# A change to a kernel

A Trainium2 kernel in raw Bass. Each change is traced through the code before it is run; then its result is given, and at the end why.

## The inputs

From the reference program:

~~~python
D_MODEL = 1024
BATCH = 1
SEQ = 256
DEPTH = 1
DEC_BATCH = 8
DEC_SEQ = 4
PAST_LEN = 256
PAGE_SIZE = 128
HEAD_DIM = 64
N_HEADS_MOBA = D_MODEL // (2 * HEAD_DIM)
N_HEADS_WIN = D_MODEL // (2 * HEAD_DIM)
MOBA_BLOCK = 256
MOBA_TOPK = 3
Q_CHUNK = 128
WIN_PATTERNS = ((128, 1), (512, 4), (2048, 16))
WIN_MAX = 2048
BAND_Q = 128
N_EXPERTS = 32
TOP_K = 4
D_EXPERT = D_MODEL
SWIGLU_LIMIT = 7.0
SWIGLU_ALPHA = 1.702
LN_EPS = 1e-5
RMS_EPS = 1e-6
ATTN_SCALE = HEAD_DIM ** -0.5
DN_ALPHA = (2 * DEPTH) ** 0.25
DN_BETA = (8 * DEPTH) ** -0.25
kernel_name = 'hybrid_moba_longnet_moe_step'
~~~

The reference program's inputs, by name, type and shape:

~~~text
x_prompt: float32 [1, 256, 1024]
x_sample: float32 [8, 4, 1024]
cache_k_moba: float32 [1, 20, 128, 8, 64]
cache_v_moba: float32 [1, 20, 128, 8, 64]
state_k_win: float32 [1, 8, 256, 8, 64]
state_v_win: float32 [1, 8, 256, 8, 64]
page_table: int32 [8, 2]
w_in: float32 [1, 1024, 3072]
gn_moba: float32 [1, 512]
gn_win: float32 [1, 512]
w_out: float32 [1, 1024, 1024]
ln1_g: float32 [1, 1024]
ln1_b: float32 [1, 1024]
w_router: float32 [1, 1024, 32]
b_router: float32 [1, 32]
w_gate_up: float32 [1, 32, 1024, 2048]
b_gate_up: float32 [1, 32, 2048]
w_down: float32 [1, 32, 1024, 1024]
b_down: float32 [1, 32, 1024]
ln2_g: float32 [1, 1024]
ln2_b: float32 [1, 1024]
~~~

## The kernel

This version passes the check below. Parts that the changes do not touch are left out, as marked.

~~~python
from contextlib import ExitStack
import numpy as np
import concourse.bass as bass
from concourse import mybir
F32 = mybir.dt.float32
I32 = mybir.dt.int32
U32 = mybir.dt.uint32
ALU = mybir.AluOpType
ACT = mybir.ActivationFunctionType
AXX = mybir.AxisListType.X
D = 1024
KC = D // 128
SEQ = 256
DB, DS = 8, 4
NS = DB * DS
T = SEQ + NS
TILES = ((0, 128), (128, 128), (256, NS))
H, HD = 8, 64
# ... lines 19 to 27 left out
SCALE = HD ** -0.5
LN_EPS, RMS_EPS = 1e-5, 1e-6
# ... lines 30 to 41 left out
A_DIST, A_MASK, A_SAMP = 0, 384, 384 * 3
SW = PAST + NS
A_END = A_SAMP + 4 * SW
def multiplicity(d):
    return sum((d % dil == 0) & (d <= win) for win, dil in PATTERNS)
def seen(d, group):
    n = (d >= 0) * (multiplicity(d) if group else 1)
    return np.where(n > 0, np.log(np.maximum(n, 1)), NEG).astype(np.float32)
def constant_tables():
    keep = np.zeros((128, C_END), np.float32)
    p = np.arange(128)
    keep[:, C_ID:C_ID + 128] = np.eye(128)
    keep[:, C_TRI:C_TRI + 128] = p[:, None] < p[None, :]
    keep[:, C_ONE:C_ONE + 128] = 1
    keep[:, C_IOTA:C_SEL] = np.arange(CHUNKS * SLOTS)
    for n in range(4):
        for e in range(2):
# ... lines 59 to 66 stand in the diff
        att[:, A_MASK + 384 * g:A_MASK + 384 * (g + 1)] = seen(d, g)
    b, h, q = p // NS, p // DS % H, p % DS
    for g in range(2):
        for quad in range(2):
            t = PAST + q[:, None]
            key = np.concatenate([np.arange(PAST), PAST + np.arange(NS) % DS])[None, :]
            dist = t - key
            s = seen(dist, g) - np.array(SLOPES)[h][:, None] * dist
            other = np.arange(NS)[None, :] // DS != 4 * quad + b[:, None]
            s[:, PAST:][other] = NEG
            at = A_SAMP + (2 * g + quad) * SW
            att[:, at:at + SW] = np.maximum(s, NEG)
    return keep, att
# ... lines 80 to 82 left out
    def on(self, ins, by=1):
# ... lines 84 to 86 left out
def build_layer(nc, x_prompt, x_sample, cache_k, cache_v, state_k, state_v, page_table, w_in, gn_moba,
                gn_win, w_out, ln1_g, ln1_b, w_router, b_router, w_gate_up, b_gate_up, w_down, b_down,
                ln2_g, ln2_b, keep_table, att_table,
# ... lines 90 to 93 left out
    def place(name, shape, at=None, dt=F32):
        size = 4 * int(np.prod(shape[1:]))
        if at is None:
            at = cursor[0]
            cursor[0] += size + (-size) % 32
        assert at + size <= nc.sbuf_usable_end, (name, at + size - nc.sbuf_usable_end)
        return nc.alloc_sbuf_tensor_at(name, shape, dt, offset=at)
# ... lines 101 to 107 left out
    outT = place("outT", [128, KC, T], at=acc_at)
    otS = place("otS", [128, 4, HD], at=acc_at + 9216)
# ... lines 110 to 120 left out
    share_at = cursor[0]
# ... lines 122 to 131 left out
    share_end = cursor[0]
    ring_at = cursor[0]
    ring = [place(f"ring{s}", [128, 4096]) for s in range(RING)]
    top_at = cursor[0]
    xtok = place("xtok", [128, D])
    ln_gs, ln_bs = place("ln_gs", [128, 256]), place("ln_bs", [128, 256])
    wrt = place("wrt", [128, KC, E], at=share_at)
    brt = place("brt", [128, E], at=share_at + 1024)
    mask3 = place("mask3", [128, 3, E], at=share_at + 1152)
    lg = place("lg", [128, 3, E], at=share_at + 1536)
# ... lines 142 to 148 stand in the diff
    headS = place("headS", [128, 2, 384])
    headPT = [place(f"headPT{i}", [128, 2, 384]) for i in range(2)]
    kstage = [None, place("kstage1", [128, G])]
    assert cursor[0] <= share_end
    bdn = place("bdn", [E, D], at=ybuf_at)
    combT = place("combT", [E, T], at=spread_at)
    at = [ring_at + 16384 * n for n in range(RING)]
    vring = [place("vring0", [128, 4, 2, G], at=at[0])] * 3 + [place("vring3", [128, 4, 2, G], at=at[5])]
    kT = [place(f"kT{m}", [128, 4, PAST], at=(at[6] + 24576 if m < 2 else at[1] - 8192) + 4096 * m) for m in range(KTURNED)]
    xT = place("xT", [128, KC, T], at=at[2])
    headPT.append(place("headPT2", [128, 2, 384], at=at[2] + 9216))
    sampPT = place("sampPT", [128, 2, 3, 128], at=at[2] + 12288)
    square = place("square", [128, SEQ], at=at[2] + 15360)
    qkT = place("qkT", [128, 16, T], at=at[3])
    vtok = place("vtok", [128, 3, 2, G], at=at[3] + 18432)
    kstage[0] = place("kstage0", [128, G], at=at[3] + 30720)
    kring = place("kring", [128, KRING, 2, G], at=at[5])
# ... lines 166 to 172 stand in the diff
    sampP = place("sampP", [128, SW])
    bank = [nc.alloc_psum_tensor(f"bank{i}", [128, 512], F32) for i in range(8)]
    names = """ident_in consts_in x_in0 x_in1 x_in2 pages_in w_in_landed0 w_in_landed1 w_in_landed2 wout_in0 wout_in1
# ... lines 176 to 182 stand in the diff
        hx_ready hx_last hx_turned hxT_ready routed logits_used expo_ready masks_ready
        weights_ready counted comb_turned combT_ready spread_down route_ready unit0 unit1 unit2 unit3 unit4
        unit5 unit6 unit7 unit_used first_in att_in blk_in gn_in bias_in bias_used picked gathered xtok_ready
        slots_turned xg_ready
        gate_up_done clipped sigmoided act_ready act_turned actT_ready pickw_turned spread_ready down_done
        y_ready mixed added y_varied y_rooted y_scaled y_centred y_gained hx_gained y_normed y_done y_moments y_shared
        sums_whole copies_out
        results_out dve_done pool_done dve_moe pass_added""".split()
    names += [f"half_in{u}" for u in range(10)]
    sems = {n: nc.alloc_semaphore(n) for n in names}
    S = type("Semaphores", (), sems)
# ... lines 194 to 220 left out
    def s_(c, n=1, rows=slice(0, 128)):
# ... lines 222 to 230 left out
    MSQ = {12: 0, 14: 1, 16: 2, 18: 3, 23: 4, 25: 5, 26: 6, 27: 7}
# ... lines 232 to 245 left out
    def mix_bank(n):
        return 6 if n in (5, 7) else 4
    def earlier_in_bank(n):
        return max([p for p in range(n) if mix_bank(p) == mix_bank(n)], default=None)
# ... lines 250 to 255 left out
    def pair_of(p):
        return slice(2 * p, 2 * p + 2) if isinstance(p, int) else bass.ds(p * 2, 2)
# ... lines 258 to 268 left out
    def further_passes(eng, more, none, first=lambda: None, last=lambda: None, otherwise=lambda: None):
# ... lines 270 to 289 left out
    def _(sp):
        for t, (t0, n) in enumerate(TILES):
            src = xp[t0:t0 + n, :] if t < 2 else xs
            sp.dma_start(hx[0:n, t, :], src).then_inc(x_in[t], 16)
# ... lines 294 to 301 left out
        def load_keys(m, ap_of, dst, sem):
            g, quad, b4 = key_jobs[m]
            b = 4 * quad + b4
# ... lines 305 to 322 left out
        def load_wout(quarter):
            c = slice(2 * quarter, 2 * quarter + 2)
# ... lines 325 to 334 left out
        for slot in range(1, SLOTS_P):
# ... lines 336 to 346 left out
        def load_unit(p, odd, u, to=None, sem=None):
            slot = slot_of(odd, u)
            dst = (ring[slot] if to is None else to)[:, :].rearrange("p (e n) -> p e n", e=2)
            if u < 8:
                src = w_gate_up[0, pair_of(p), 128 * u:128 * u + 128, :].rearrange("e p n -> p e n")
            else:
                v = 256 * (u - 8)
                src = w_down[0, pair_of(p), v:v + 256, :].rearrange("e (p c) n -> p e (c n)", c=2)
            sp.dma_start(dst, src).then_inc(unit_in[slot] if sem is None else sem, 16)
        def load_last_pair():
            p, m = PAIRS - 1, PAIRS // 2 - 1
            for u in range(8):
                unit_free(m, 1, u)
                dst = ring[slot_of(1, u)][:, :].rearrange("p (e k n) -> p e k n", e=2, k=2)
                k, c = 256 * (u % 4), slice(D * (u // 4), D * (u // 4) + D)
# ... lines 362 to 368 left out
            src = w_down[0, pair_of(p), 768:1024, :].rearrange("e (p c) n -> p e c n", c=2)
            for c in range(2):
                sp.dma_start(dst[:, :, c, :], src[:, :, c, :]).then_inc(half_in[8 + c], 16)
            sp.sem_inc(unit_in[slot_of(1, UNITS - 1)], 16)
        def load_bias(p):
            src = b_gate_up[0, pair_of(p), :].rearrange("e (n c) -> e n c", c=512)
            for n in range(4):
                sp.dma_start(bias_rows[32 * n:32 * n + 2, :], src[:, n, :]).then_inc(S.bias_in, 16)
# ... lines 377 to 390 left out
        sp.wait_ge(S.head_mixed, 5)
# ... lines 392 to 394 left out
        sp.wait_ge(S.head_mixed, 8)
        sp.dma_start(bdn[:, :], b_down[0]).then_inc(S.bdn_in, 16)
        sp.wait_ge(S.msq_done, 8)
# ... lines 398 to 411 left out
        for q in range(4):
            r, c = slice(NS * q, NS * q + NS), slice(256 * q, 256 * q + 256)
# ... lines 414 to 458 left out
        def store_half(t, half):
            c = slice(512 * half, 512 * half + 512)
# ... lines 461 to 476 left out
    def _(pool):
        state_rows = iter([(b, *sd) for b in range(DB) for sd in ((state_k, k_win_s), (state_v, v_win_s))])
        def copy_state(n):
            for _ in range(n):
                b, src, dst = next(state_rows)
                pool.dma_start(dst[0, b, 0:PAST].rearrange("s h d -> s (h d)"),
                               src[0, b].rearrange("s h d -> s (h d)")).then_inc(S.copies_out, 16)
        def block_queries(g):
            pool.wait_ge(S.proj_copied, copied_at(slot_of_tile(g, 0, 3)))
            for j in range(4):
                for half in range(2):
                    r = slice(64 * half, 64 * half + 64)
                    nc.gpsimd.tensor_copy(
                        qblk[r, g, :, j, 8 * j + 4 * half:8 * j + 4 * half + 4],
                        qkT[r, 8 * g + j, SEQ:T].rearrange("p (b q) -> p b q", b=DB)).then_inc(S.qblk_ready, 1)
# ... lines 492 to 531 left out
        def add_bias(x, t, gained, done, nth):
            n = TILES[t][1]
            for half in range(2):
                c = slice(512 * half, 512 * half + 512)
                pool.wait_ge(gained, 2 * nth + half + 1)
                nc.gpsimd.tensor_tensor(x[0:n, t, c], x[0:n, t, c], ln_b[0:n, c], ALU.add).then_inc(done, 1)
        pool.wait_ge(S.ln1_in, 32)
        for nth in range(2):
            add_bias(hx, ORDER[nth], S.hx_gained, S.hx_ready, nth)
# ... lines 541 to 543 left out
    def _(pe):
        def turn(out, in_):
            return nc.tensor.transpose(out, in_, ident[0:in_.shape[0], 0:in_.shape[0]])
        pe.wait_ge(S.ident_in, 16)
        for t, (t0, n) in enumerate(TILES):
            pe.wait_ge(x_in[t], 16)
            for k in range(KC):
                ins = turn(bank[k][:, t0:t0 + n], hx[0:n, t, 128 * k:128 * k + 128])
                if t == 2:
                    ins.then_inc(S.x_turned, 1)
        def project(slot):
# ... lines 555 to 566 left out
                                           start=(k == 0), stop=(k == KC - 1))
                else:
                    ins = nc.tensor.matmul(out[:, 0:256], xT[:, k, 128 * c:128 * c + 128], w[:, k, :],
                                           start=(k == 0), stop=(k == KC - 1))
            if kind == 2 and half == 1 and c == 1:
                for k in range(KC):
                    for n, blk in enumerate((b - 1, b)):
                        ins = nc.tensor.matmul(out[NS * n:NS * n + NS, 256:512], xT[:, k, SEQ:T], wblk[:, blk % 3, k, :],
                                               start=(k == 0), stop=(k == KC - 1), tile_position=(0, NS * n))
            ins.then_inc(S.projected, 1)
# ... lines 577 to 585 stand in the diff
            if n:
                pe.wait_ge(S.probs_copied, 2 * n)
            for part in range(2):
                for r in range(2):
                    rows = slice(64 * r, 64 * r + 64)
                    q, k = qkT[rows, 8 * g + j, :], qkT[rows, 8 * g + 4 + j, :]
                    if part == 0:
                        nc.tensor.matmul(bank[2 + r][:, 0:256], q[:, 128:256], k[:, 0:256], start=True, stop=True)
                    else:
                        nc.tensor.matmul(bank[2 + r][:, 256:384], q[:, 0:128], k[:, 0:128], start=True,
                                         stop=True).then_inc(S.head_scored, 1)
        def turn_rows(i, slot):
# ... lines 598 to 603 left out
            if i == 3:
                pe.wait_ge(S.samp_taken, 3)
            for j in range(4):
                ins = turn(bank[5][0:rows, 128 * j:128 * j + 128], qkT[:, 8 * g + 4 + j, t0:t0 + rows])
            ins.then_inc(S.kv_turned, 1)
        def turn_keys(m, slot):
            pe.wait_ge(k_landed[m % KRING], 32 * (m // KRING + 1))
            for c in range(2):
# ... lines 612 to 615 left out
                for j in range(4):
                    ins = turn(bank[5 + c][:, 128 * j:128 * j + 128], kring[:, m % KRING, c, 128 * j:128 * j + 128])
                ins.then_inc(S.keys_turned, 1)
        def samp_scores(q):
            g, quad = divmod(q, 2)
            if q == 1:
                pe.wait_ge(S.samp_copied, 2)
            if q == 2:
                pe.wait_ge(S.samp_taken, 2)
# ... lines 625 to 630 left out
            for part in range(2):
                for j in range(4):
                    for b4 in range(4):
                        out = bank[7][32 * b4:32 * b4 + 32, 0:PAST] if part == 0 else bank[7][32 * b4:32 * b4 + 32, PAST:SW]
                        k = kT[(4 * q + b4) % KTURNED][:, j, :] if part == 0 else qkT[:, 8 * g + 4 + j, SEQ:T]
                        ins = nc.tensor.matmul(out, qblk[:, g, 4 * quad + b4, j, :], k, start=(j == 0), stop=(j == 3),
                                               tile_position=(0, 32 * b4))
            ins.then_inc(S.samp_scored, 1)
        def samp_turn(q):
            pe.wait_ge(S.samp_scaled, q + 1)
            turn(bank[7][:, 0:128], sampP[:, 0:128])
            turn(bank[7][:, 128:256], sampP[:, 128:256])
            turn(bank[7][0:NS, 256:384], sampP[:, 256:SW]).then_inc(S.samp_turned, 1)
        def samp_mix(q):
# ... lines 645 to 648 left out
            if q == 1:
                pe.wait_ge(S.samp_taken, 1)
# ... lines 651 to 654 left out
            for c in range(3):
                for b4 in range(4):
                    p = slice(32 * b4, 32 * b4 + 32)
                    lhs = sampPT[:, q % 2, c, p] if c < 2 else sampPT[0:NS, q % 2, 2, p]
                    rhs = vring[q][:, b4, c, :] if c < 2 else vtok[0:NS, 2, g, :]
                    ins = nc.tensor.matmul(out[p, :], lhs, rhs, start=(c == 0), stop=(c == 2),
                                           tile_position=(0, 32 * b4))
            ins.then_inc(S.samp_mixed, 1)
        def head_turn(n):
            for r in range(2):
                pe.wait_ge(S.head_scaled, 2 * n + r + 1)
                for c, at in enumerate((256, 0, 128)):
                    ins = turn(bank[2 + r][:, 128 * c:128 * c + 128], headS[:, r, at:at + 128])
                ins.then_inc(S.probs_turned, 1)
        def head_mix(n):
            g, j = divmod(n, 4)
            pe.wait_ge(S.probs_copied, 2 * n + 2)
            pe.wait_ge(S.vtok_ready, 6 * g + (2 if j < 2 else 4))
            p = earlier_in_bank(n)
            if p is not None:
                pe.wait_ge(S.msq_taken, p + 1)
# ... lines 676 to 682 stand in the diff
                    v = vtok[:, part, g, 64 * (2 * j + r):64 * (2 * j + r) + 64]
                    rows = slice(64 * r, 64 * r + 64)
                    if part == 0:
                        nc.tensor.matmul(out[rows, 0:256], v, P[:, r, 0:256], start=True, stop=False)
                    else:
                        ins = nc.tensor.matmul(out[rows, 128:256], v, P[:, r, 256:384], start=False, stop=True)
# ... lines 689 to 696 stand in the diff
            t0, rows = TILES[t]
            kw = {"tile_position": (0, NS * half)} if t == 2 else {}
            return nc.tensor.matmul(out_bank(t, half), outT[:, k, t0:t0 + rows], wout[:, k, 512 * half:512 * half + 512],
                                    start=(k == 0), stop=(k == KC - 1), **kw)
        def out_first(t, ks):
            for k in ks:
                for half in range(2):
# ... lines 704 to 710 stand in the diff
            if step == 25:
# ... lines 712 to 723 stand in the diff
            if slot < SLOTS_P:
                project(slot)
            else:
                out_part(slot)
# ... lines 728 to 734 stand in the diff
            if slot in KROWS:
                turn_rows(KROWS[slot], slot)
            if slot in KEY:
                turn_keys(KEY[slot], slot)
            if slot in SAMP_SCORE:
                samp_scores(SAMP_SCORE[slot])
            if slot in SAMP_TURN:
                samp_turn(SAMP_TURN[slot])
            if slot in SAMP_MIX:
                samp_mix(SAMP_MIX[slot])
            if slot in TURN:
# ... lines 746 to 753 stand in the diff
            for a in range(2):
                if nth < 2:
                    pe.wait_ge(S.hx_ready, 2 * nth + a + 1)
                else:
                    pe.wait_ge(S.hx_last, a + 1)
                if nth:
                    pe.wait_ge(S.hxT_ready, 2 * nth)
                for k in range(4 * a, 4 * a + 4):
                    ins = turn(bank[4 + 2 * a][:, 128 * (k % 4):128 * (k % 4) + rows], hx[0:rows, t, 128 * k:128 * k + 128])
                ins.then_inc(S.hx_turned, 1)
        def logits_product(nth):
            t = ORDER[nth]
            t0, rows = TILES[t]
            if nth == 0:
                pe.wait_ge(S.router_in, 32)
            for k in range(KC):
                if k % 4 == 0:
                    pe.wait_ge(S.hxT_ready, 2 * nth + k // 4 + 1)
                ins = nc.tensor.matmul(bank[LOGIT_BANK[nth]][0:rows, 0:E], outT[:, k, t0:t0 + rows], wrt[:, k, :],
                                       start=(k == 0), stop=(k == KC - 1))
            ins.then_inc(S.routed, 1)
        def keep_warm(n, tiles_done):
            pe.wait_ge(S.hx_varied, tiles_done)
            for _ in range(n):
# ... lines 778 to 784 stand in the diff
            ins.then_inc(S.attended, 1)
        pe.wait_ge(S.outT_scaled, 2)
        for k in range(4, KC):
            for half in range(2):
                ins = out_product(2, half, k)
        ins.then_inc(S.attended, 1)
        for k in range(4, KC):
            ins = out_product(1, 0, k)
        ins.then_inc(S.attended, 1)
        turn_hx(0)
# ... lines 795 to 815 left out
        def turn_comb():
            pe.wait_ge(S.weights_ready, 3)
            for t, (t0, rows) in enumerate(TILES):
                ins = turn(bank[4][0:E, t0:t0 + rows], comb[0:rows, t, :])
            ins.then_inc(S.comb_turned, 1)
        def add_biases():
# ... lines 822 to 831 left out
            for q in range(4):
                r, c = slice(NS * q, NS * q + NS), slice(256 * q, 256 * q + 256)
                nc.tensor.matmul(bank[4][r, 0:256], ident[0:NS, 0:NS], hx[0:NS, 2, c], start=True, stop=True,
                                 tile_position=(0, NS * q))
                ins = nc.tensor.matmul(bank[4][r, 256:512], combT[:, SEQ:T], bdn[:, c], start=True, stop=True,
                                       tile_position=(0, NS * q))
# ... lines 838 to 847 left out
        def turn_slots(i, a):
            pe.wait_ge(S.xtok_ready, i * 2 + 2)
            for k in range(4 * a, 4 * a + 4):
                ins = turn(bank[7 - a][:, 128 * (k % 4):128 * (k % 4) + 128], xtok[:, 128 * k:128 * k + 128])
# ... lines 852 to 872 left out
        def turn_weights(i, copied_before):
            pe.wait_ge(S.picked, i * 2 + 2)
            pe.wait_ge(S.xtok_ready, copied_before)
            for t, (t0, rows) in enumerate(TILES):
                ins = turn(bank[6][:, t0:t0 + rows], pickw[0:rows, t, :])
            ins.then_inc(S.pickw_turned, 1)
        def turn_act(i, copied_before, halves=(0, 1)):
            for a in halves:
# ... lines 881 to 885 left out
                for j in range(4 * a, 4 * a + 4):
                    f = 256 * (j // 2)
                    ins = turn(bank[7 - a][:, 128 * (j % 4):128 * (j % 4) + 128], up[:, f + j % 2:f + 256:2])
# ... lines 889 to 908 left out
        def mix_samples(out, start):
            for q in range(4):
                ins = nc.tensor.matmul(out[NS * q:NS * q + NS, 0:256], spread[:, SEQ:T],
                                       ybuf[:, 256 * q:256 * q + 256], start=start, stop=True,
                                       tile_position=(0, NS * q))
# ... lines 914 to 928 left out
        def begin_gate_up(i):
# ... lines 930 to 932 left out
            for n in range(4):
                r = slice(32 * n, 32 * n + 2)
                for e in range(2):
                    ins = nc.tensor.matmul(bank[n][64 * e:64 * e + 64, :],
                                           keep[r, C_SEL + SLOTS * e:C_SEL + SLOTS * (e + 1)],
                                           bias_rows[r, :], start=True, stop=False, tile_position=(32 * n, 64 * e))
# ... lines 939 to 1050 left out
                         stop=True).then_inc(S.y_shared, 1)
    @block.scalar
    def _(act):
        act.dma_start(ident, keep_table[:, C_ID:C_ID + 128]).then_inc(S.ident_in, 16)
        act.dma_start(page_sb[:, :], page_table.rearrange("b j -> (b j)").unsqueeze(0)).then_inc(S.pages_in, 16)
        act.dma_start(gn_rows[0:4, :], gn_moba.rearrange("a (k p) -> (a k) p", p=128)).then_inc(S.gn_in, 16)
        act.dma_start(gn_rows[4:8, :], gn_win.rearrange("a (k p) -> (a k) p", p=128)).then_inc(S.gn_in, 16)
        act.dma_start(keep[:, C_TRI:C_END], keep_table[:, C_TRI:C_END]).then_inc(S.consts_in, 16)
        def copy(out, in_, **kw):
            return nc.scalar.activation(out, in_, ACT.Copy, **kw)
        for k in range(1, KC, 2):
# ... lines 1062 to 1068 stand in the diff
            if i >= 2:
                act.wait_ge(k_stored[i % 2], stored_after(i))
            copy(kstage[i % 2][0:rows, :], bank[5][0:rows, :]).then_inc(S.kstage_ready, 1)
        def copy_keys(m):
            act.wait_ge(S.keys_turned, 2 * m + 1)
            if m >= KTURNED:
                act.wait_ge(S.samp_scored, (m - KTURNED) // 4 + 1)
            copy(kT[m % KTURNED][:, :, 0:128], bank[5][:, :].rearrange("p (j c) -> p j c", j=4)).then_inc(S.keys_copied_act, 1)
        def exponentials(n):
            for r in range(2):
                for t, cols in ((0, slice(256, 384)), (1, slice(0, 256))):
                    act.wait_ge(S.head_maxed, 4 * n + 2 * r + t + 1)
                    nc.scalar.activation(headS[:, r, cols], headS[:, r, cols], ACT.Exp, bias=s_(c_max + 4 * n + 2 * r + t),
# ... lines 1082 to 1086 left out
            nc.scalar.activation(sampP[:, :], sampS[:, :], ACT.Exp, bias=s_(c_smax + q),
                                 accum_out=s_(c_ssum + q)).then_inc(S.samp_exped, 1)
        def samp_probs(q):
            act.wait_ge(S.samp_turned, q + 1)
            if q >= 2:
                act.wait_ge(S.samp_mixed, q - 1)
            copy(sampPT[:, q % 2, 0:2, :], bank[7][:, 0:256].rearrange("p (c q) -> p c q", c=2)).then_inc(S.samp_copied, 1)
            copy(sampPT[0:NS, q % 2, 2, :], bank[7][0:NS, 256:384]).then_inc(S.samp_copied, 1)
        def squares(n):
            act.wait_ge(S.head_mixed, n + 1)
# ... lines 1097 to 1105 stand in the diff
        for slot in range(STEPS):
            if slot < SLOTS_P and not is_v(slot):
                b, c = divmod(slot, 2)
                g, kind, half = BLOCKS[b]
                act.wait_ge(S.projected, slot + 1)
                copy(qkT[:, 8 * g + 4 * kind + 2 * half + c, :], bank[slot % 2][:, 0:T]).then_inc(S.proj_copied, 1)
            if slot in KROWS:
                k_rows(KROWS[slot])
            if slot in KEY:
                copy_keys(KEY[slot])
# ... lines 1116 to 1119 left out
            if slot in SAMP_SCORE:
                samp_exponentials(SAMP_SCORE[slot])
            if slot in SAMP_TURN:
                samp_probs(SAMP_TURN[slot])
            if slot in TURN:
                n = TURN[slot]
                act.wait_ge(S.probs_turned, 2 * n + 1)
                if n >= 4:
                    act.wait_ge(S.head_mixed, n - 3)
                copy(headPT[n % 4][:, 0, :], bank[2][:, 0:384]).then_inc(S.probs_copied, 1)
# ... lines 1130 to 1142 stand in the diff
            nc.scalar.activation(mv[:, 1:2], mv[:, 1:2], ACT.Sqrt).then_inc(rooted, 1)
        def normalise(x, t, scaled, centred, nth):
            n = TILES[t][1]
            mv = s_(c_mv + 4 * t, 4, slice(0, n))
            act.wait_ge(scaled, nth + 1)
            for half in range(2):
                c = slice(512 * half, 512 * half + 512)
                nc.scalar.activation(x[0:n, t, c], x[0:n, t, c], ACT.Identity, bias=mv[:, 2:3],
                                     scale=mv[:, 1:2]).then_inc(centred, 1)
        def copy_turned(nth):
            t0, rows = TILES[ORDER[nth]]
            for a in range(2):
                act.wait_ge(S.hx_turned, 2 * nth + a + 1)
                copy(outT[:, 4 * a:4 * a + 4, t0:t0 + rows],
                     bank[4 + 2 * a][:, :].rearrange("p (k c) -> p k c", k=4)[:, :, 0:rows]).then_inc(S.hxT_ready, 1)
# ... lines 1158 to 1164 stand in the diff
        copy_turned(0)
        root(ORDER[2], S.hx_varied, S.hx_rooted, 2)
        copy_turned(1)
        copy_turned(2)
        act.wait_ge(S.logits_used, 3)
        nc.scalar.activation(s_(c_exp, 12), s_(c_diff, 12), ACT.Exp).then_inc(S.expo_ready, 1)
        def take_gathered(i):
            for a in range(2):
                act.wait_ge(S.gathered, i * 2 + (a + 1))
                copy(xtok[:, 512 * a:512 * a + 512], bank[6 + a][:, :]).then_inc(S.xtok_ready, 1)
# ... lines 1175 to 1178 left out
        def sigmoids(i, ns=range(4)):
            for n in ns:
                c = slice(256 * n, 256 * n + 256)
# ... lines 1182 to 1228 left out
        nc.scalar.activation(s_(c_junk), s_(c_junk), ACT.Sqrt)
        further_passes(act, more, none, first=take_lower, otherwise=take_lower)
        def root_y(nth, t, c):
            act.wait_ge(S.y_varied, nth + 1)
            nc.scalar.activation(s_(c_mv + 4 * t + c), s_(c_mv + 4 * t + c), ACT.Sqrt).then_inc(S.y_rooted, 1)
# ... lines 1234 to 1242 left out
    def _(dve):
        step = Count(S.dve_done)
        def link(ins):
            dve.wait_ge(step.sem, step.on(ins))
        V = nc.vector
# ... lines 1248 to 1263 left out
        def head_front(n):
            g, j = divmod(n, 4)
            for r in range(2):
                link(V.scalar_tensor_tensor(headB[:, r, :], att[:, A_DIST:A_DIST + 384], -SLOPES[2 * j + r],
                                            att[:, A_MASK + 384 * g:A_MASK + 384 * g + 384], ALU.mult, ALU.add))
# ... lines 1269 to 1271 left out
                link(V.scalar_tensor_tensor(headS[:, r, :], bank[2 + r][:, 0:384], SCALE, headB[:, r, :],
                                            ALU.mult, ALU.add))
                dve.sem_inc(S.head_summed, 1)
                for t, cols in ((0, slice(256, 384)), (1, slice(0, 256))):
                    V.tensor_reduce(s_(c_max + 4 * n + 2 * r + t), headS[:, r, cols], AXX, ALU.max,
                                    negate=True).then_inc(S.head_maxed, 1)
        def head_scale(n):
            for r in range(2):
                c = 4 * n + 2 * r
                dve.wait_ge(S.head_exped, c + 2)
                link(V.reciprocal(s_(c_rec + c, 2), s_(c_sum + c, 2)))
# ... lines 1283 to 1292 left out
        def samp_scale(q):
            dve.wait_ge(S.samp_exped, q + 1)
            link(V.reciprocal(s_(c_srec + q), s_(c_ssum + q)))
            V.tensor_scalar(sampP[:, :], sampP[:, :], s_(c_srec + q), None, ALU.mult).then_inc(S.samp_scaled, 1)
        def samp_sum(q):
# ... lines 1298 to 1300 left out
            V.scalar_tensor_tensor(sampS[:, :], bank[7][:, 0:SW], SCALE,
                                   att[:, A_SAMP + SW * q:A_SAMP + SW * (q + 1)], ALU.mult, ALU.add).then_inc(S.samp_summed, 1)
            dve.wait_ge(S.samp_summed, q + 1)
            V.tensor_reduce(s_(c_smax + q), sampS[:, :], AXX, ALU.max, negate=True).then_inc(S.samp_maxed, 1)
        def samp_take(q):
            dve.wait_ge(S.samp_mixed, q + 1)
            V.tensor_tensor(sampM[:, :].rearrange("p (h d) -> p h d", h=H),
                            bank[5 if q == 2 else 7][:, :].rearrange("p (h d) -> p h d", h=H), spread_over(heads, HD),
                            ALU.mult).then_inc(S.samp_taken, 1)
            dve.wait_ge(S.samp_taken, q + 1)
            link(V.tensor_reduce(otS[:, q, :], sampM[:, :].rearrange("p (h d) -> p d h", h=H), AXX, ALU.add))
        def take_out(n):
            dve.wait_ge(S.squared, n + 1)
            V.tensor_scalar(outT[:, n, 0:SEQ], bank[mix_bank(n)][:, 0:256], gnT[:, n:n + 1], None,
# ... lines 1315 to 1326 stand in the diff
            sq = sampM[:, 0:2 * HD].rearrange("p (q d) -> p q d", q=2)
            a = s_(c_sssq + 2 * g, 2)
            link(V.tensor_tensor(sq, o, o, ALU.mult))
            link(V.tensor_reduce(a, sq, AXX, ALU.add))
            V.tensor_scalar(a, a, 1.0 / HD, RMS_EPS, ALU.mult, ALU.add).then_inc(S.rms_summed, 1)
        def samp_norm(g):
            o, a = otS[:, 2 * g:2 * g + 2, :], s_(c_sssq + 2 * g, 2)
            dve.wait_ge(S.rms_rooted, g + 1)
            link(V.reciprocal(a, a))
            V.tensor_tensor(o, o, spread_over(a, HD), ALU.mult).then_inc(S.outs_normed, 1)
# ... lines 1337 to 1343 stand in the diff
            dve.wait_ge(step.sem, step.n)
            o = outT[:, 4 * g:4 * g + 4, SEQ:T]
            V.tensor_tensor(o, o, spread_over(gnT[:, 4 * g:4 * g + 4], NS), ALU.mult).then_inc(S.outT_scaled, 1)
        for slot in range(STEPS):
            if slot in TURN:
                head_scale(TURN[slot])
            if slot in SAMP_TURN:
                samp_scale(SAMP_TURN[slot])
            if slot < SLOTS_P and is_v(slot):
                v_rows(slot)
# ... lines 1354 to 1360 left out
            if slot in MSQ:
                take_squares(MSQ[slot])
# ... lines 1363 to 1367 left out
                samp_sum(SAMP_SCORE[slot])
            if slot in SAMP_MIX:
                samp_take(SAMP_MIX[slot])
            if slot in TURN:
                n = TURN[slot]
                dve.wait_ge(S.probs_turned, 2 * n + 2)
                if n >= 4:
                    dve.wait_ge(S.head_mixed, n - 3)
                V.tensor_copy(headPT[n % 4][:, 1, :], bank[3][:, 0:384]).then_inc(S.probs_copied, 1)
            if slot in MIX:
# ... lines 1378 to 1394 stand in the diff
            mv = s_(c_mv + 4 * t, 4, slice(0, n))
            link(V.bn_aggr(mv[:, 0:2], s_(c_stat + 12 * t, 12, slice(0, n)).rearrange("p (a c) -> p a c", a=2)))
            V.tensor_scalar(mv[:, 1:2], mv[:, 1:2], LN_EPS, None, ALU.add).then_inc(varied, 1)
        def scales(t, nth, rooted, scaled):
            mv = s_(c_mv + 4 * t, 4, slice(0, TILES[t][1]))
            dve.wait_ge(rooted, nth + 1)
            link(V.reciprocal(mv[:, 1:2], mv[:, 1:2]))
            V.scalar_tensor_tensor(mv[:, 2:3], mv[:, 0:1], -1.0, mv[:, 1:2], ALU.mult, ALU.mult).then_inc(scaled, 1)
        def gain(x, t, nth, centred, gained):
            n = TILES[t][1]
            for half in range(2):
                c = slice(512 * half, 512 * half + 512)
                dve.wait_ge(centred, 2 * nth + half + 1)
                V.tensor_tensor(x[0:n, t, c], x[0:n, t, c], ln_g[0:n, c], ALU.mult).then_inc(gained, 1)
        def statistics(nth, halves=(0, 1)):
            t = ORDER[nth]
            n = TILES[t][1]
            for half in halves:
# ... lines 1413 to 1415 left out
                c = slice(512 * half, 512 * half + 512)
                o = bank[2 * t + half][:, :] if t < 2 else (bank[5][0:NS, :], upper[:, :])[half]
                link(V.scalar_tensor_tensor(hx[0:n, t, c], hx[0:n, t, c], ALPHA, o, ALU.mult, ALU.add))
                link(V.bn_stats(s_(c_stat + 12 * t + 6 * half, 6, slice(0, n)), hx[0:n, t, c]))
# ... lines 1420 to 1425 left out
        def choose(nth):
            t = ORDER[nth]
            n = TILES[t][1]
            dve.wait_ge(S.routed, nth + 1)
            link(V.tensor_tensor(lg[0:n, t, :], bank[LOGIT_BANK[nth]][0:n, 0:E], brt[0:n, :], ALU.add))
# ... lines 1431 to 1437 left out
            V.tensor_reduce(mask3[:, t, :], chosen[:, t].rearrange("p k e -> p e k"), AXX, ALU.add).then_inc(S.masks_ready, 1)
            dve.wait_ge(S.masks_ready, nth + 1)
            link(V.tensor_scalar(posm[0:n, t, :], mask3[0:n, t, :], -4096.0, 4096.0, ALU.mult, ALU.add))
        def slot_numbers():
            dve.wait_ge(S.counted, 1)
            places = bank[3][:, 0:2 * E].rearrange("p (t e) -> p t e", t=2)
            step.on(V.tensor_tensor(posm[:, 0:2, :], posm[:, 0:2, :], places, ALU.add))
            step.on(V.tensor_tensor(posm[0:NS, 2, :], posm[0:NS, 2, :], bank[3][0:NS, 2 * E:3 * E], ALU.add))
            dve.wait_ge(step.sem, step.n)
        def weights():
            tot = s_(c_tot, 3)
            dve.wait_ge(S.expo_ready, 1)
            link(V.tensor_reduce(tot, expo, AXX, ALU.add))
            link(V.reciprocal(tot, tot))
# ... lines 1452 to 1455 left out
            for t in range(3):
                V.tensor_reduce(comb[:, t, :], weighted[:, t].rearrange("p k e -> p e k"), AXX,
                                ALU.add).then_inc(S.weights_ready, 1)
            dve.wait_ge(S.weights_ready, 3)
        def largest_counts():
            cnt = s_(c_cnt, 17, slice(0, 1))
# ... lines 1462 to 1480 left out
        link(V.reciprocal(mv[:, 1:2], mv[:, 1:2]))
        for half in range(2):
            c = slice(512 * half, 512 * half + 512)
            link(V.scalar_tensor_tensor(hx[:, 1, c], hx[:, 1, c], mv[:, 0:1], ln_g[:, c], ALU.subtract, ALU.mult))
            V.scalar_tensor_tensor(hx[:, 1, c], hx[:, 1, c], mv[:, 1:2], ln_b[:, c], ALU.mult, ALU.add).then_inc(S.hx_last, 1)
# ... lines 1486 to 1503 left out
        def swiglu(i, first=0, end=4):
            dve.wait_ge(S.act_turned, i * 2)
            for n in range(first, end + 1):
                if n < end:
                    c = slice(256 * n, 256 * n + 256)
# ... lines 1509 to 1513 left out
                    V.scalar_tensor_tensor(up[:, c], up[:, c], 1.0, gate[:, c], ALU.add, ALU.mult).then_inc(S.dve_moe, 1)
                if n > first:
                    c = slice(256 * n - 256, 256 * n)
# ... lines 1517 to 1519 left out
        def add_mixed(i):
            for j in range(5):
                t, half = divmod(j, 2)
                c = slice(512 * half, 512 * half + 512)
# ... lines 1524 to 1526 left out
                V.tensor_tensor(o, o, new, ALU.add).then_inc(S.added, 1)
        def start_sums():
            for j in range(4):
                t, half = divmod(j, 2)
                c = slice(512 * half, 512 * half + 512)
                dve.wait_ge(S.spread_down, j + 1)
                V.scalar_tensor_tensor(acc[:, t, c], hx[:, t, c], ALPHA, bank[4 + half][:, :],
                                       ALU.mult, ALU.add).then_inc(S.added, 1)
            dve.wait_ge(S.spread_down, 5)
            link(V.tensor_scalar(acc_s[:, :], bank[4][:, 0:256], ALPHA, None, ALU.mult))
            V.tensor_tensor(acc_s[:, :], acc_s[:, :], bank[4][:, 256:512], ALU.add).then_inc(S.added, 1)
# ... lines 1538 to 1581 left out
        def y_statistics(t, after):
# ... lines 1583 to 1587 left out
            V.tensor_scalar(mv[t][:, 1:2], mv[t][:, 1:2], LN_EPS, None, ALU.add).then_inc(S.y_varied, 1)
# ... lines 1589 to 1592 left out
        V.scalar_tensor_tensor(mv[2][:, 1:2], mv[2][:, 0:1], mv[2][:, 0:1], mv[2][:, 1:2], ALU.mult,
                               ALU.add).then_inc(S.y_moments, 1)
        dve.wait_ge(S.y_rooted, 1)
        link(V.reciprocal(mv[0][:, 1:2], mv[0][:, 1:2]))
# ... lines 1597 to 1602 left out
        V.tensor_scalar(mv[2][:, 0:1], mv[2][:, 0:1], -1.0, LN_EPS, ALU.mult, ALU.add).then_inc(S.y_varied, 1)
        dve.wait_ge(S.y_rooted, 2)
        link(V.reciprocal(mv[1][:, 1:2], mv[1][:, 1:2]))
        for half in range(2):
            c = slice(512 * half, 512 * half + 512)
# ... lines 1608 to 1610 left out
        link(V.reciprocal(mv[2][:, 0:1], mv[2][:, 0:1]))
        def gain_and_bias(out, sums, mean, rstd, g, b):
            link(V.scalar_tensor_tensor(out, sums, mean, g, ALU.subtract, ALU.mult))
            V.scalar_tensor_tensor(out, out, rstd, b, ALU.mult, ALU.add).then_inc(S.y_done, 1)
        gain_and_bias(acc_s[:, :], bank[6][:, 0:256], mv[2][:, 2:3], mv[2][:, 0:1], ln_gs[:, :], ln_bs[:, :])
        for half in range(2):
            c = slice(512 * half, 512 * half + 512)
# ... lines 1618 to 1622 left out
_OUTS = [(1, SEQ, D), (DB, DS, D), (1, 1, SEQ, H, HD), (1, 1, SEQ, H, HD), (1, DB, DS, H, HD), (1, DB, DS, H, HD),
         (1, 1, SEQ, H, HD), (1, 1, SEQ, H, HD), (1, DB, PAST + DS, H, HD), (1, DB, PAST + DS, H, HD)]
def kernel(**inputs):
# ... lines 1626 to 1629 left out
    keep_table, att_table = constant_tables()
    given = {name: inputs[name] for name in _INS} | {"keep_table": keep_table, "att_table": att_table}
    for name, a in given.items():
        a = np.ascontiguousarray(a)
# ... lines 1634 to 1640 left out
~~~

## The check

Each version is built for the chip and then run in the instruction-level simulator with its race detector on. The run must end, and the outputs must be finite and agree with the reference within bounds. A version can fail by a data race, a semaphore race, a deadlock, NaN or inf, wrong values, a read of memory that it has not written, or a refusal by the build. The simulator fills memory that was never written with NaN and refuses most reads of bytes that still belong to an earlier tile.

## Change 1, to the kernel above

~~~diff
--- before.py
+++ after.py
@@ -59,8 +59,11 @@
             keep[32 * n + e, C_SEL + e * SLOTS:C_SEL + (e + 1) * SLOTS] = 1
     keep[p, C_HEAD + p // DS % H] = 1
     keep[:, C_MEAN:C_MEAN + 128] = (p[:, None] % NS == p[None, :] % NS) * 0.25
-    att = np.zeros((128, A_END + 128), np.float32)
-    att[:, A_END:] = (p[:, None] // HD == p[None, :] // HD) / HD
+    att = np.zeros((128, A_END + 544), np.float32)
+    att[p, A_END + p // HD] = 1 / HD
+    for j in range(4):
+        for r in range(2):
+            att[32 * j + r, A_END + 32 + 128 * j + HD * r:A_END + 32 + 128 * j + HD * r + HD] = 1
     d = np.concatenate([128 + p[:, None] - np.arange(256), p[:, None] - np.arange(128)], 1)
     att[:, A_DIST:A_DIST + 384] = d
     for g in range(2):
@@ -142,7 +145,7 @@
     page_sb = place("page_sb", [1, 16], at=share_at + 1920, dt=I32)
     gn_rows = place("gn_rows", [KC, 128], at=share_at + 1984)
     gnT = place("gnT", [128, KC], at=share_at + 2496)
-    blk64 = place("blk64", [128, 128], at=share_at + 2560)
+    blk = place("blk", [128, 32], at=share_at + 2560)
     cursor[0] = share_at + 4096
     att = place("att", [128, A_END])
     headB = place("headB", [128, 2, 384])
@@ -166,7 +169,8 @@
     wblk = place("wblk", [128, 3, KC, 256], at=at[6])
     wout = place("wout", [128, KC, D], at=at[6])
     cursor[0] = top_at
-    msq = place("msq", [128, 4, SEQ])
+    msq = place("msq", [128, 2, SEQ])
+    heads_of = place("heads_of", [128, 512])
     upper = place("upper", [NS, 512], at=top_at)
     headPT.append(place("headPT3", [128, 2, 384]))
     sampS = place("sampS", [128, SW])
@@ -176,7 +180,8 @@
         wout_in2 wout_in3 k_landed0 k_landed1 k_landed2 k_landed3 v_landed0 v_landed1 v_landed2 v_landed3 ln1_in
         router_in bdn_in ln2_in x_turned xT_even xT_odd projected proj_copied kv_turned vtok_ready kstage_ready
         k_stored0 k_stored1 gn_turned gn_ready head_scored head_summed head_maxed head_exped head_scaled probs_turned
-        probs_copied head_mixed out_taken squared msq_done msq_taken msq_rooted outT_ready
+        probs_copied head_mixed out_taken squared msq_done msq_taken msq_rooted msq_inverted
+        means_spread outT_ready
         keys_turned keys_copied_act keys_copied_dve samp_scored samp_summed samp_maxed samp_exped samp_scaled
         samp_turned samp_copied samp_mixed samp_taken qblk_ready rms_summed rms_rooted outs_normed
         outs_turned outT_scaled attended hx_varied hx_scaled hx_rooted upper_ready hx_centred
@@ -577,9 +582,20 @@
         def mean_squares(n):
             pe.wait_ge(S.out_taken, n + 1)
             if n == 0:
-                pe.wait_ge(S.blk_in, 16)
-            nc.tensor.matmul(bank[mix_bank(n)][:, 256:512], blk64[:, :], square[:, :], start=True,
-                             stop=True).then_inc(S.msq_done, 1)
+                pe.wait_ge(S.blk_in, 32)
+            r = slice(32 * (n % 4), 32 * (n % 4) + 32)
+            nc.tensor.matmul(bank[mix_bank(n)][r, 256:512], blk[:, 0:32], square[:, :], start=True, stop=True,
+                             tile_position=(0, 32 * (n % 4))).then_inc(S.msq_done, 1)
+        def spread_means(g, pair):
+            pe.wait_ge(S.msq_inverted, g + 1)
+            if g == 0:
+                pe.wait_ge(S.outT_ready, pair)
+            out = bank[6 if g and pair else 4]
+            for c in range(2):
+                j = 2 * pair + c
+                ins = nc.tensor.matmul(out[:, 256 * c:256 * c + 256], heads_of[:, 128 * j:128 * j + 128], msq[:, g, :],
+                                       start=True, stop=True)
+            ins.then_inc(S.means_spread, 1)
         def head_scores(n):
             g, j = divmod(n, 4)
             pe.wait_ge(S.proj_copied, copied_at(slot_of_tile(g, 1, j)))
@@ -676,7 +692,7 @@
             elif n:
                 pe.wait_ge(S.keys_copied_dve, 16)
             if n == 4:
-                pe.wait_ge(S.outT_scaled, 1)
+                pe.wait_ge(S.outT_ready, 2)
             out, P = bank[mix_bank(n)], headPT[n % 4]
             for part in range(2):
                 for r in range(2):
@@ -689,8 +705,12 @@
             ins.then_inc(S.head_mixed, 1)
         def turn_samples(g):
             pe.wait_ge(S.outs_normed, g + 1)
+            if g == 0:
+                pe.wait_ge(S.probs_copied, 16)
+            else:
+                pe.wait_ge(S.samp_taken, 4)
             for n in range(2):
-                turn(bank[4][0:64, 128 * n:128 * n + 128], otS[:, 2 * g + n, :]).then_inc(S.outs_turned, 1)
+                turn(bank[7 if g else 2][0:64, 128 * n:128 * n + 128], otS[:, 2 * g + n, :]).then_inc(S.outs_turned, 1)
         def out_bank(t, half):
             return bank[5][NS * half:NS * half + NS, :] if t == 2 else bank[2 * t + half][:, :]
         def out_product(t, half, k):
@@ -704,7 +724,7 @@
                     out_product(t, half, k)
         def out_part(step):
             if step == 24:
-                pe.wait_ge(S.outT_ready, 1)
+                pe.wait_ge(S.outT_ready, 2)
                 pe.wait_ge(S.vtok_ready, v_at(23))
                 pe.wait_ge(wout_in[0], 16)
                 out_first(0, (0, 1))
@@ -712,12 +732,16 @@
                 pe.wait_ge(wout_in[1], 16)
                 out_first(0, (2, 3))
             if step == 26:
-                pe.wait_ge(S.probs_copied, 16)
+                pe.wait_ge(S.outT_scaled, 1)
                 out_first(1, (0, 1))
             if step == 27:
-                out_first(1, (2, 3))
+                out_first(1, (2,))
+                mean_squares(7)
+                out_first(1, (3,))
             if step == 28:
-                pe.wait_ge(S.outT_scaled, 1)
+                for pair in range(2):
+                    spread_means(1, pair)
+                turn_samples(1)
                 pe.wait_ge(S.kstage_ready, 6)
                 out_first(2, range(4))
         for slot in range(STEPS):
@@ -728,7 +752,7 @@
             if slot == 1:
                 pe.wait_ge(S.gn_in, 32)
                 turn(bank[7][:, 0:KC], gn_rows[:, :]).then_inc(S.gn_turned, 1)
-            if slot in MSQ:
+            if slot in MSQ and slot < 27:
                 mean_squares(MSQ[slot])
             if slot in SCORE:
                 head_scores(SCORE[slot])
@@ -746,8 +770,10 @@
                 head_turn(TURN[slot])
             if slot in MIX:
                 head_mix(MIX[slot])
-            if slot in (20, 28):
-                turn_samples(0 if slot == 20 else 1)
+            if slot in (20, 21):
+                spread_means(0, slot - 20)
+            if slot == 25:
+                turn_samples(0)
         def turn_hx(nth):
             t = ORDER[nth]
             rows = TILES[t][1]
@@ -778,7 +804,7 @@
                 nc.tensor.matmul(bank[5][:, :], ident, keep[:, 0:512], start=True, stop=True)
         pe.wait_ge(wout_in[2], 16)
         pe.wait_ge(wout_in[3], 16)
-        pe.wait_ge(S.outT_ready, 3)
+        pe.wait_ge(S.outT_ready, 4)
         for half in range(2):
             for k in range(4, KC):
                 ins = out_product(0, half, k)
@@ -1062,7 +1088,8 @@
             act.wait_ge(S.x_turned, k + 1)
             copy(xT[:, k, :], bank[k][:, 0:T]).then_inc(S.xT_odd, 1)
         act.dma_start(att[:, :], att_table[:, 0:A_END]).then_inc(S.att_in, 16)
-        act.dma_start(blk64[:, :], att_table[:, A_END:A_END + 128]).then_inc(S.blk_in, 16)
+        act.dma_start(blk[:, :], att_table[:, A_END:A_END + 32]).then_inc(S.blk_in, 16)
+        act.dma_start(heads_of[:, :], att_table[:, A_END + 32:A_END + 544]).then_inc(S.blk_in, 16)
         def k_rows(i):
             rows = TILES[i % 3][1]
             act.wait_ge(S.kv_turned, i + 1)
@@ -1097,9 +1124,9 @@
             if n:
                 act.wait_ge(S.msq_done, n)
             nc.scalar.activation(square[:, :], bank[mix_bank(n)][:, 0:256], ACT.Square).then_inc(S.squared, 1)
-        def root_means(taken, cols, nth):
-            act.wait_ge(S.msq_taken, taken)
-            nc.scalar.activation(msq[:, cols, :], msq[:, cols, :], ACT.Sqrt).then_inc(S.msq_rooted, 1)
+        def root_means(g):
+            act.wait_ge(S.msq_taken, 4 * g + 4)
+            nc.scalar.activation(msq[:, g, :], msq[:, g, :], ACT.Sqrt).then_inc(S.msq_rooted, 1)
         def root_samples(g):
             act.wait_ge(S.rms_summed, g + 1)
             nc.scalar.activation(s_(c_sssq + 2 * g, 2), s_(c_sssq + 2 * g, 2), ACT.Sqrt).then_inc(S.rms_rooted, 1)
@@ -1130,13 +1157,12 @@
             if slot in MIX:
                 squares(MIX[slot])
             if slot == 19:
-                root_means(4, slice(0, 4), 0)
+                root_means(0)
                 root_samples(0)
             if slot == 26:
-                root_means(6, slice(0, 2), 1)
+                root_samples(1)
             if slot == 27:
-                root_samples(1)
-                root_means(8, slice(2, 4), 2)
+                root_means(1)
         def root(t, varied, rooted, nth):
             mv = s_(c_mv + 4 * t, 4, slice(0, TILES[t][1]))
             act.wait_ge(varied, nth + 1)
@@ -1158,7 +1184,7 @@
         root(ORDER[0], S.hx_varied, S.hx_rooted, 0)
         normalise(hx, ORDER[0], S.hx_scaled, S.hx_centred, 0)
         act.wait_ge(S.attended, 3)
-        act.wait_ge(S.outT_ready, 3)
+        act.wait_ge(S.outT_ready, 4)
         copy(upper[:, :], bank[5][NS:2 * NS, :]).then_inc(S.upper_ready, 1)
         root(ORDER[1], S.hx_varied, S.hx_rooted, 1)
         normalise(hx, ORDER[1], S.hx_scaled, S.hx_centred, 1)
@@ -1315,12 +1341,15 @@
                             ALU.mult).then_inc(S.out_taken, 1)
         def take_squares(n):
             dve.wait_ge(S.msq_done, n + 1)
-            V.tensor_scalar(msq[:, n % 4, :], bank[mix_bank(n)][:, 256:512], RMS_EPS, None, ALU.add).then_inc(S.msq_taken, 1)
-        def scale_out(nth, n, count):
-            m = slice(n % 4, n % 4 + count)
-            dve.wait_ge(S.msq_rooted, nth + 1)
-            link(V.reciprocal(msq[:, m, :], msq[:, m, :]))
-            V.tensor_tensor(outT[:, n:n + count, 0:SEQ], outT[:, n:n + count, 0:SEQ], msq[:, m, :],
+            r = slice(32 * (n % 4), 32 * (n % 4) + 32)
+            V.tensor_scalar(msq[r, n // 4, :], bank[mix_bank(n)][r, 256:512], RMS_EPS, None, ALU.add).then_inc(S.msq_taken, 1)
+        def invert_means(g):
+            dve.wait_ge(S.msq_rooted, g + 1)
+            V.reciprocal(msq[:, g, :], msq[:, g, :]).then_inc(S.msq_inverted, 1)
+        def scale_out(g, pair):
+            dve.wait_ge(S.means_spread, 2 * g + pair + 1)
+            o = outT[:, 4 * g + 2 * pair:4 * g + 2 * pair + 2, 0:SEQ]
+            V.tensor_tensor(o, o, bank[6 if g and pair else 4][:, :].rearrange("p (c q) -> p c q", c=2),
                             ALU.mult).then_inc(S.outT_ready, 1)
         def samp_squares(g):
             o = otS[:, 2 * g:2 * g + 2, :]
@@ -1337,7 +1366,7 @@
         def samp_place(g):
             for quad in range(2):
                 dve.wait_ge(S.outs_turned, 2 * g + 2)
-                src = bank[4][0:64, 128 * quad:128 * quad + 128].rearrange("p (b j r q) -> p r j b q", b=4, j=4, r=2)
+                src = bank[7 if g else 2][0:64, 128 * quad:128 * quad + 128].rearrange("p (b j r q) -> p r j b q", b=4, j=4, r=2)
                 for r in range(2):
                     dst = outT[64 * r:64 * r + 64, 4 * g:4 * g + 4, SEQ + 16 * quad:SEQ + 16 * quad + 16]
                     step.on(V.tensor_copy(dst.rearrange("p j (b q) -> p j b q", b=4), src[:, r]))
@@ -1378,17 +1407,20 @@
                 take_out(MIX[slot])
             if slot == 19:
                 samp_squares(0)
-                scale_out(0, 0, 4)
+                invert_means(0)
                 samp_norm(0)
-            if slot == 20:
+            if slot in (20, 21):
+                scale_out(0, slot - 20)
+            if slot == 25:
                 samp_place(0)
             if slot == 26:
                 samp_squares(1)
+                samp_norm(1)
             if slot == 27:
-                scale_out(1, 4, 2)
-                samp_norm(1)
-                scale_out(2, 6, 2)
+                invert_means(1)
             if slot == 28:
+                for pair in range(2):
+                    scale_out(1, pair)
                 samp_place(1)
         def variance(t, varied):
             n = TILES[t][1]
~~~

### Trace

1. Hunks in order.
- Tables: `att` grows from `A_END + 128` to `A_END + 544` columns. 32 hold `1 / HD`, then 512 hold ones at rows 32j+r.
- Placement: `blk` [128,32] replaces `blk64`. `msq` becomes [128,2,256] and `heads_of` [128,512] follows it.
- Semaphores `msq_inverted` and `means_spread` are new.
- PE: `mean_squares` writes one quadrant. `spread_means` is new (banks 4, 6). `head_mix(4)` waits `outT_ready` 2. `turn_samples` uses banks 2 and 7. The waits of steps 24, 26 and 28 change, and `mean_squares(7)` moves inside step 27. Spreads run at 20, 21 and 28, and sample turns at 25 and 28. The tail waits `outT_ready` 4.
- ACT: two loads on `blk_in`; `root_means(g)` at 19 and 27, `root_samples(1)` at 26; `upper` waits `outT_ready` 4.
- DVE: quadrant `take_squares`, `invert_means`, `scale_out(g, pair)` from PSUM, `samp_place` from banks 2 and 7, new slots.

2. Space. `msq` was 4*256*4 = 4096 B. Now it is 2048, and `heads_of` is 2048. `headPT3` still starts at top_at + 4096. `blk` takes 128 B where `blk64` took 512. No growth.

3. Who writes the new operands? `blk` and `heads_of` come from two DMAs, each adding 16 to `blk_in`. PE waits 32 at n = 0, a total that only both complete DMAs can reach. PE reads `heads_of` later on the same queue. The source columns A_END..+32 and A_END+32..+544 end exactly at the table width. `xtok` also covers `heads_of`, but ACT fills it only after `gathered`, which PE raises after the spreads have completed.

4. Arithmetic. For n = 0 the product is `blk[:, 0:32]` transposed by `square`. Row 0 is the mean over partitions 0..63, row 1 over 64..127, rows 2..31 are 0. For n = 3 the rows are 96..127 with `tile_position` (0, 96), which matches the output start. `take_squares` adds 1e-6 and writes the same partitions of `msq[r, n // 4]`. After n = 0..3 all 128 partitions of group 0 are written, and after 4..7 those of group 1. Root and reciprocal give 1000 in the unused rows, which is finite. For j = 2 `heads_of` has ones at row 64, columns 256..319, and row 65, columns 320..383. Thus output partition m gets the inverse root of head half m // 64, and the unused rows are multiplied by 0. No NaN enters, and `scale_out` views the bank as [128,2,256], matching tiles 4g+2pair and the next.

5. Two `start=True` products share a bank in `spread_means`, columns 0..255 and 256..511. Does the second destroy the first? The Trainium skill's PSUM page says the flag clears bits and leaves data. Neither half accumulates later, so both values stand.

6. Bank 4 for group 0. At slot 20 PE waits `msq_inverted` 1, which follows `msq_rooted` 1 and `msq_taken` 4, so the reads of heads 0..3 are over. Pair 0 raises `means_spread` 1, and DVE reads and raises `outT_ready` 1. At 21 PE waits 1, writes pair 1, and DVE raises 2. `head_mix(4)` waits 2 before writing the bank.

7. Can `head_mix(4)` come ahead of `spread_means(0, 1)` on PE and hang? `MIX` is in the left-out lines. The old wait on `outT_scaled` 1 needed the turn at the end of slot 20, so head 4 mixes after slot 20. `MSQ` puts its squares at 23, ahead of that slot's MIX, so the mix is at 21 or 22. Slot 21 would hang. Nothing printed shows that entry; the spacing of `MSQ` (25, 26, 27 for consecutive bank users) suggests one slot earlier, 22. No hang follows from the printed lines.

8. Slots 19 to 21 otherwise. DVE at 19: `samp_squares(0)`, then `invert_means(0)` waits `msq_rooted` 1. ACT at 19 waits `msq_taken` 4, raised by DVE at 18. DVE's spread consumers stand at the slot end, as do PE's producers. No cycle.

9. `turn_samples(0)` at 25 writes bank 2, rows 0..63. Are all head probabilities out? It waits `probs_copied` 16. Old `out_part(26)` waited 16 at the head of slot 26, so `TURN[7]` is at most 25, and in slot 25 TURN precedes the sample turn on PE, ACT and DVE. DVE reads bank 2 in `samp_place(0)` and raises `outT_scaled` 1 only after `step` is waited. PE waits that before `out_first(1, (0, 1))` writes banks 2 and 3. The removed `probs_copied` wait is covered by the one at slot 25. `otS[:, 0:2]` is untouched meanwhile, since later takes write indices 2 and 3.

10. Slots 26 and 27. ACT `squares(7)` needs `msq_done` 7, from `mean_squares(6)` at PE slot 26. DVE `samp_squares(1)` raises `rms_summed` 2, ACT roots, and DVE `samp_norm(1)` continues. At 27 PE's `mean_squares(7)` waits `out_taken` 8, which DVE raises with the mix of head 7. That mix is no later than 26, because in the old code squares preceded MIX in slot 27. DVE takes msq 8, ACT roots, and DVE inverts to 2. The product goes to bank 6 while groups are open in banks 2 and 3, so their bits are not cleared.

11. Slot 28. `msq_inverted` 2 implies `msq_taken` 8, so banks 4 and 6 are free for pairs 0 and 1, and DVE picks the same banks. Bank 7: `samp_taken` 4 ends the last sample read, and `outs_normed` 2 comes from slot 26. PE issues all spreads and turns before DVE needs them: `means_spread` 3 and 4, `outs_turned` 4. Banks 4 and 6 are next written by `turn_hx(0)`, after `outT_ready` 4. Any later use of bank 7 follows `outT_scaled` 2.

12. `upper` covers all of `msq` on rows 0..31. ACT waits `outT_ready` 4, which needs `means_spread` 4, so PE has finished reading `msq`. Same-engine reads on DVE: `scale_out` reads `outT` written by `take_out`, ordered through `out_taken`, PE's square product and `msq_done`.

13. SP waits `msq_done` 8 before a load whose target is left out. That point used to end the reads of `square`, in ring slot 2, while `heads_of` and `msq` lie past the ring. Nothing printed places a load over them that early.

14. Weighing: no fault follows from the printed lines. The riskiest new access is PE's sample turn into bank 2, closed by `pe.wait_ge(S.probs_copied, 16)` and, on its far side, by `pe.wait_ge(S.outT_scaled, 1)`. The remaining doubt is the unprinted slot of head 4's mix. The forecast is a pass.

Verdict before the run: it passes the check (chance of passing: 87 in 100).

### Result

The version passed the check. It also gave the right result on a Trainium2 chip.

## Why change 1 passed

A near version failed with a data race:

~~~text
PsumBankConflict: PSUM bank conflict (core 0): PE WRITE(bank4) and the earlier PE WRITE(bank4) both use PSUM bank 4, partitions 0-31, and nothing orders them: the earlier instruction is PE instruction #544 and engine PE is only synchronized with PE instructions through #491. PSUM collision: two Tensor Engine matmuls from different row tiles (stationary operands at SBUF partitions 0 and 32, tiling mode 32x128) write the same PSUM bank quadrant (partitions 0-127 and 0-127) without ordering. The PE array runs different row tiles of one tiling mode concurrently; on trn2 this is NRT error 1004 (PSUM_COLLISION) at 4 or more fp32 columns per matmul and silently wrong sums at 1-2 columns.
[cut]
~~~

From that version to this one (the hunks that bear on the fault; 4 others are left out):

~~~diff
--- before.py
+++ after.py
@@ -60,9 +60,9 @@
     keep[p, C_HEAD + p // DS % H] = 1
     keep[:, C_MEAN:C_MEAN + 128] = (p[:, None] % NS == p[None, :] % NS) * 0.25
-    att = np.zeros((128, A_END + 160), np.float32)
+    att = np.zeros((128, A_END + 544), np.float32)
     att[p, A_END + p // HD] = 1 / HD
     for j in range(4):
         for r in range(2):
-            att[32 * j + r, A_END + 32 + HD * r:A_END + 32 + HD * r + HD] = 1
+            att[32 * j + r, A_END + 32 + 128 * j + HD * r:A_END + 32 + 128 * j + HD * r + HD] = 1
     d = np.concatenate([128 + p[:, None] - np.arange(256), p[:, None] - np.arange(128)], 1)
     att[:, A_DIST:A_DIST + 384] = d
@@ -592,7 +593,7 @@
             out = bank[6 if g and pair else 4]
             for c in range(2):
-                r = slice(64 * pair + 32 * c, 64 * pair + 32 * c + 32)
-                ins = nc.tensor.matmul(out[:, 256 * c:256 * c + 256], blk[r, 32:160], msq[r, g, :], start=True, stop=True,
-                                       tile_position=(64 * pair + 32 * c, 0))
+                j = 2 * pair + c
+                ins = nc.tensor.matmul(out[:, 256 * c:256 * c + 256], heads_of[:, 128 * j:128 * j + 128], msq[:, g, :],
+                                       start=True, stop=True)
             ins.then_inc(S.means_spread, 1)
         def head_scores(n):
~~~

The easiest place to break is `spread_means`, where two products write one PSUM bank back to back on the PE: columns `256 * c:256 * c + 256` of `out`. Disjoint columns are not enough. The PSUM page and the message give the rule: matmuls from different row tiles of one tiling mode must not write one bank quadrant without ordering.

This version contracts over all 128 partitions: `heads_of[:, 128 * j:128 * j + 128], msq[:, g, :]`, with no `tile_position`. Both products therefore occupy the full height of the array, and no second row tile exists to run beside the first. The table line with `A_END + 32 + 128 * j + HD * r` picks the head instead: only rows 32j and 32j+1 of block j hold ones. The other rows multiply finite values by zero.

The near version picked the head by row tile: `blk[r, 32:160], msq[r, g, :]` with `tile_position=(64 * pair + 32 * c, 0)`. For pair 0 that is rows 0 and 32 into `bank 4`. The message names the same things: stationary operands at SBUF partitions 0 and 32, tiling mode 32x128, bank 4. It prints no source line, so the match to group 0, pair 0 is likely; group 1, pair 0 has the same shape. At 256 fp32 columns each, both sources predict error 1004 on the chip; the near version there is not run.

The trace in hindsight. The forecast was right. No step that the forecast rests on is false. Step 1 misreads the table: of the 32 columns only the first two hold `1 / HD`, since `p // HD` is 0 or 1, and the rest are zero, as step 4 has it. Step 4 worked out the full-height product and its zero rows, and this is what makes the version safe, but it was used only for values. Step 5 came to the exact pair of writes, asked only whether `start=True` clears the other half, and never asked about row tiles. Step 14 then named the turn into bank 2 as the riskiest access, which the near run does not bear out. Step 7 left open the slot of head 4's mix; the clean end excludes slot 21, so by the trace's own bounds it is 22. Steps 7 and 13 rested on left-out lines. The pass shows no race from the load in step 13 in the simulator.

To carry over. When a change makes several matmuls write one PSUM bank, check the stationary operands' start partitions and heights as well as the output columns and `start` flags: unordered writes from different row tiles of one tiling mode to one bank quadrant collide even on disjoint columns, while full-height products do not.
